# A change to a kernel

A Trainium2 kernel in Tile. Each change is traced through the code before it is run; then its result is given, and at the end why.

## The inputs

From the reference program:

~~~python
D_MODEL = 1024
BATCH = 1
SEQ = 512
DEPTH = 1
D_PLE = 256
EPS = 1e-6
GLA_HEADS = 4
GLA_DK = 64
GLA_DV = 128
GLA_LOWRANK = 16
GLA_TAU = 16.0
GLA_CHUNK = 64
GLA_QK = GLA_HEADS * GLA_DK
GLA_V = GLA_HEADS * GLA_DV
CONV_WIDTH = D_MODEL // 2
CONV_K = 3
D_MIX = GLA_V + CONV_WIDTH
IN_SPLIT_SIZES = (GLA_QK, GLA_QK, GLA_V, GLA_V, GLA_LOWRANK, CONV_WIDTH, CONV_WIDTH, CONV_WIDTH)
D_IN = sum(IN_SPLIT_SIZES)
IN_SPLIT_POINTS = tuple(int(c) for c in np.cumsum(IN_SPLIT_SIZES)[:-1])
N_GROUPS = 4
EXPERTS_PER_GROUP = 4
N_EXPERTS = N_GROUPS * EXPERTS_PER_GROUP
TOP_K = 2
D_EXPERT = D_MODEL // 2
kernel_name = "hymba_gla_shortconv_hiermoe_ple"
_drawn_inputs = setup_inputs
def setup_inputs(seed: int = 0) -> dict:
    key = jax.random.key(seed)
    ks = jax.random.split(key, 24)
    f32 = jnp.float32
    def nrm(k, shape, scale):
        return jax.random.normal(k, shape, f32) * scale
    def gain(k, shape):
        return 1.0 + 0.02 * jax.random.normal(k, shape, f32)
    L = DEPTH
    return {
        "x": nrm(ks[0], (BATCH, SEQ, D_MODEL), 1.0),
        "p": nrm(ks[1], (DEPTH, BATCH, SEQ, D_PLE), 1.0),
        "g_mix": gain(ks[2], (L, D_MODEL)),
        "w_in": nrm(ks[3], (L, D_MODEL, D_IN), D_MODEL ** -0.5),
        "w_gla_gate": nrm(ks[4], (L, GLA_LOWRANK, GLA_QK), GLA_LOWRANK ** -0.5),
        "b_gla_gate": nrm(ks[5], (L, GLA_QK), 0.1),
        "g_gla_out": gain(ks[6], (L, GLA_DV)),
        "w_conv": nrm(ks[7], (L, CONV_K, CONV_WIDTH), CONV_K ** -0.5),
        "w_out": nrm(ks[8], (L, D_MIX, D_MODEL), D_MIX ** -0.5),
        "g_moe": gain(ks[9], (L, D_MODEL)),
        "w_group": nrm(ks[10], (L, D_MODEL, N_GROUPS), D_MODEL ** -0.5),
        "b_group": nrm(ks[11], (L, N_GROUPS), 0.01),
        "w_router": nrm(ks[12], (L, D_MODEL, N_EXPERTS), D_MODEL ** -0.5),
        "b_router": nrm(ks[13], (L, N_EXPERTS), 0.01),
        "w_exp_gate": nrm(ks[14], (L, N_EXPERTS, D_MODEL, D_EXPERT), D_MODEL ** -0.5),
        "w_exp_up": nrm(ks[15], (L, N_EXPERTS, D_MODEL, D_EXPERT), D_MODEL ** -0.5),
        "w_exp_down": nrm(ks[16], (L, N_EXPERTS, D_EXPERT, D_MODEL), D_EXPERT ** -0.5),
        "g_ple": gain(ks[17], (L, D_MODEL)),
        "w_ple_gate": nrm(ks[18], (L, D_MODEL, D_MODEL), D_MODEL ** -0.5),
        "w_ple_proj": nrm(ks[19], (L, D_PLE, D_MODEL), D_PLE ** -0.5),
        "g_final": gain(ks[20], (D_MODEL,)),
    }
def setup_inputs(seed=0):
    import zlib
    import numpy as np
    out = dict(_drawn_inputs(seed))
    spreads = {}
    factors = {'b_gla_gate': 2.73,
     'g_gla_out': 5.081,
     'g_moe': 3.58,
     'b_group': 4.377,
     'b_router': 8.0,
     'g_ple': 8.0,
     'g_final': 2.952}
    for name, (base, spread) in spreads.items():
        noise = np.random.default_rng([zlib.crc32(name.encode()), seed]).standard_normal(out[name].shape)
        drawn = base * np.exp(spread * noise) if base else spread * noise
        out[name] = __import__('jax').numpy.asarray(drawn.astype(out[name].dtype))
    for name, factor in factors.items():
        out[name] = (out[name] * factor).astype(out[name].dtype)
    return out
~~~

## The kernel

This version passes the check below. Parts that the changes do not touch are left out, as marked.

~~~python
from contextlib import ExitStack
import concourse.bass as bass
import concourse.tile as tile
from concourse import mybir
from concourse.masks import make_identity
from concourse._compat import with_exitstack
F32 = mybir.dt.float32
F32R = mybir.dt.float32r
BF16 = mybir.dt.bfloat16
I32 = mybir.dt.int32
U8 = mybir.dt.uint8
AF = mybir.ActivationFunctionType
OP = mybir.AluOpType
AX = mybir.AxisListType
PSUM = bass.MemoryType.PSUM
P = 128
S = 512
D = 1024
NT = S // P
# ... lines 20 to 25 left out
NE = 16
# ... lines 27 to 32 left out
CAP = 96
# ... lines 34 to 44 left out
class Stream:
    def __init__(self, nc, pool, cap):
        self.nc, self.hl, self.cap, self.rest, self.held = nc, pool, cap, 0, []
        self.free, self.specs, self.loaded, self.ready, self.live = [], [], [], [], 0
    def add_slots(self, pool, n):
        self.free += [(pool, f"raw{i}") for i in range(n)]
        self.load()
    def add(self, src, r0, nk, c0, cn, c1=None, c1n=0, gain=None):
        self.specs.append((src, r0, nk, c0, cn, c1, c1n, gain))
    def slot(self, cols, dt=F32):
        at = self.free.pop(0)
        return at, at[0].tile([P, cols], dt, tag=at[1], name=at[1])
    def give(self, at):
        if len(self.held) < self.rest:
            self.held.append(at)
        else:
            while len(self.held) > self.rest:
                self.free.append(self.held.pop(0))
            self.free.append(at)
        self.load()
    def load(self, n=99, parts=1, eng=None):
        eng = eng or self.nc.sync
        while n and self.free and self.specs:
            n -= 1
            spec = self.specs.pop(0)
            if callable(spec):
                spec()
                continue
            src, r0, nk, c0, cn, c1, c1n, gain = spec
            w = cn + c1n
            at, raw = self.slot(nk * w)
            v = raw.rearrange("p (k c) -> p k c", k=nk)
            rows = src[r0:r0 + nk * P, :].rearrange("(k p) c -> p k c", p=P)
            for i in range(parts):
                ks = slice(nk // parts * i, nk // parts * (i + 1))
                eng.dma_start(v[:, ks, :cn], rows[:, ks, c0:c0 + cn])
                if c1n:
                    eng.dma_start(v[:, ks, cn:], rows[:, ks, c1:c1 + c1n])
            self.loaded += [(raw, nk // 2, w, 0, None, gain), (raw, nk // 2, w, 1, at, gain)]
    def split(self, hi=None, lo=None, eng=None, later=False):
        eng = eng or self.nc.vector
        raw, n, w, i, at, gain = self.loaded.pop(0)
# ... lines 87 to 91 left out
        if gain is None:
            self.nc.scalar.copy(hi, rw)
            los.append(lambda: eng.tensor_sub(lo, rw, hi.bitcast(F32)))
        else:
            for j in range(n):
                c_, g_ = slice(j * w, (j + 1) * w), gain[:, n * i + j:n * i + j + 1]
                self.nc.scalar.activation(hi[:, c_], rw[:, c_], AF.Copy, scale=g_)
                los.append(lambda c_=c_, g_=g_: eng.scalar_tensor_tensor(
                    lo[:, c_], rw[:, c_], g_, hi[:, c_].bitcast(F32), op0=OP.mult, op1=OP.subtract))
        self.ready.append([(hi[:, j * w:(j + 1) * w], lo[:, j * w:(j + 1) * w]) for j in range(n)])
# ... lines 102 to 123 left out
def hymba_layer(ctx, tc, x, p, g_mix, w_in, w_gla_gate, b_gla_gate, g_gla_out, w_conv, w_out,
# ... lines 125 to 129 left out
    ve, se, pe, ge, sy = nc.vector, nc.scalar, nc.tensor, nc.gpsimd, nc.sync
    ctx.enter_context(tc.manual_schedule())
    def pool(stack, name, bufs, **kw):
        return stack.enter_context(tc.tile_pool(name=name, bufs=bufs, **kw))
    consts = pool(ctx, "consts", 1)
    small = pool(ctx, "small", 4)
    ring = pool(ctx, "ring", 1)
    hlp = pool(ctx, "hlp", 6)
    ps = pool(ctx, "ps", 4, space=PSUM)
# ... lines 139 to 143 left out
        return ps.tile([P, HALF], F32, tag="mm", name=name)
    def aux_ps(name):
        return psa.tile([P, HALF], F32, tag="aux", name=name)
    def half(i):
        return slice(i * HALF, (i + 1) * HALF)
    def tok(t):
        return slice(t * P, (t + 1) * P)
    W = Stream(nc, hlp, 6)
    def add_columns(src, c0, c1=None, c1n=0, gain=None):
        for i in range(2):
            W.add(src, HALF * i, 4, c0, HALF, c1, c1n, gain if gain is None else gain[:, 4 * i:4 * i + 4])
    xt = [ring.tile([P, 2 * D], F32, tag=f"x{i}", name=f"xs{i}") for i in range(2)]
# ... lines 156 to 169 left out
    key = consts.tile([P, NT, NE], F32, name="key")
# ... lines 171 to 174 left out
    rtp = pool(ctx, "rtp", 2)
# ... lines 176 to 216 left out
    def load_x(t):
        for i in range(2):
            sy.dma_start(X(t)[:, half(i)], x[tok(t), half(i)])
# ... lines 220 to 227 left out
    se.preload_act_table_set("natural_log_exp_and_others")
    W.free += [(ring, f"raw{i}") for i in range(3)]
    W.load(1, 2)
    load_x(1)
    W.load(1, 2)
# ... lines 233 to 238 left out
    W.load()
# ... lines 240 to 265 left out
    def scale_in(t):
        junk, r = xn[t], rin[t]
        se.mul(junk[0], X(t)[:, half(0)], r)
        ve.tensor_scalar(junk[1], X(t)[:, half(1)], r, None, op0=OP.mult)
# ... lines 270 to 284 left out
        ve.tensor_tensor(mxo, mi, mj, op=OP.bitwise_xor)
        ve.tensor_tensor(mgt, mj, mi, op=OP.is_gt)
        ve.tensor_tensor(mxo, mxo, mgt, op=OP.mult)
# ... lines 288 to 302 left out
    def va_out(t, pp):
# ... lines 304 to 307 left out
        vt.append(v_)
# ... lines 309 to 353 left out
    def proj_steps(names, done):
        ws, dst = [], []
        def step(k):
            if k == 0:
                dst.extend(mm_ps(n_) for n_ in names)
            if k % 2 == 0:
                ws.extend(W.take())
# ... lines 361 to 371 left out
    def qk_out(c, pq):
        d_ = t2k(f"qkT{c}")
        if c < 2:
            se.mul(d_, pq, DK ** -0.5)
        else:
            se.copy(d_, pq)
        (qT if c < 2 else kT).append(d_)
# ... lines 379 to 383 left out
        se.activation(ab, pz, AF.Abs, bias=bgla[:, pr:pr + 1])
        ve.tensor_scalar(m, pz, bgla[:, pr:pr + 1], 0.0, op0=OP.add, op1=OP.min)
    def decay2(pr):
        ab, m = dc[pr]
        se.activation(ab, ab, AF.Exp, scale=-1.0)
        se.activation(ab, ab, AF.Ln, bias=ones[:, 0:1])
# ... lines 390 to 392 left out
        cum.append(cu)
# ... lines 394 to 398 left out
    qz = [[X(2 * i + pr)[:, half(1)].rearrange("p (c h t) -> p c h t", h=2, t=64) for pr in range(NP)]
# ... lines 400 to 411 left out
    scs = ring.tile([P, 2 * D], F32, tag="raw3", name="scs")
# ... lines 413 to 420 left out
    def lev_sub(b):
        fac[b] = []
        for pr in range(NP):
# ... lines 424 to 426 left out
            ge.tensor_tensor(fv[:, :, 0, :], ref, cv[:, :, 0, :], op=OP.subtract)
            ge.tensor_tensor(fv[:, :, 1, :], cv[:, :, 1, :], ref, op=OP.subtract)
            fac[b].append(Fq)
# ... lines 430 to 465 left out
    def state_exp(pr):
        e = txk(f"Ec{pr}")
        se.activation(e, cum[pr], AF.Exp, scale=1.0 / TAU)
        qE.append(e)
        kd = txk(f"kd{pr}")
        cv, kdv = (z.rearrange("p (c t) -> p c t", t=P)[:, :3] for z in (cum[pr], kd))
        ge.tensor_tensor(kdv, cv[:, :, P - 1:P].to_broadcast([P, 3, P]), cv, op=OP.subtract)
        se.activation(kdv, kdv, AF.Exp, scale=1.0 / TAU)
        kE.append(kdv)
    def state_mul(pr):
        e = qE[pr]
        El.append(mc.tile([P, NT], F32, name=f"el{pr}"))
# ... lines 478 to 489 left out
    def o_mm(c):
# ... lines 491 to 502 left out
        to.append(X(c)[:, half(1)])
# ... lines 504 to 523 left out
        se.activation(osq[c], pm, AF.Ln, scale=1.0 / DV, bias=epst)
        se.activation(osq[c], osq[c], AF.Exp, scale=-0.5)
    def o_out(c):
        ve.scalar_tensor_tensor(to[c], to[c], ggla, osq[c], op0=OP.mult, op1=OP.mult)
# ... lines 528 to 548 left out
    def c_out(i, pj):
        cT.append(X(i)[:, half(0)])
        se.copy(cT[i], pj)
    cus = []
    def u_out(i, pj):
        cus.append(mw.tile([P, S + 2], F32, tag="cu", name=f"cu{i}", bufs=4))
# ... lines 555 to 562 left out
    def y_tiles():
        y01["c"] = ring.tile([P, 2 * D], F32R, tag="raw3", name="yc01")
        y01["g"] = ring.tile([P, 2 * D], F32R, tag="raw4", name="yg01")
# ... lines 566 to 585 left out
    def g_out(i, pj):
        sgs.append(t2k(f"sg{i}"))
# ... lines 588 to 626 left out
    def keep(tiles, dt):
        tiles.append(W.slot(2 * D, dt))
    def read_p():
        at, pi = W.slot(NT * DPLE)
        pi = pi.rearrange("p (t c) -> p t c", t=NT)
        sy.dma_start(pi, p.rearrange("(t p) c -> p t c", p=P))
        pin.extend((at, pi))
    def p_tr(k):
# ... lines 635 to 641 left out
        pT.append((hh, hl))
# ... lines 643 to 645 left out
    def ple(j):
        i, k = divmod(j, 2)
        t, ci = divmod(i, 2)
        if j < 2:
            wp.extend(W.take())
        if k == 0:
            pps_[i] = mm_ps(f"pp{t}_{ci}")
        (xh, xl), (wh, wl) = pT[k], wp[k]
        for n, (a, b_) in enumerate(((xh, wh), (xh, wl), (xl, wh))):
            pe.matmul(pps_[i], a[:, tok(t)], b_[:, half(ci)], start=(k + n == 0), stop=(k == 1 and n == 2))
        if k:
            ple_out(i)
        if j == 15:
            W.done(2)
    def ple_out(i):
        t, ci = divmod(i, 2)
        prj_[t, ci] = prjs[t // 2][1][:, half(2 * (t % 2) + ci)]
# ... lines 663 to 665 left out
    for i in range(2):
        for t in range(NT):
            sy.dma_start(X(t)[:, half(i)], x[tok(t), half(i)])
    W.add_slots(ringb, 6)
    se.preload_act_table_set("natural_log_exp_and_others")
    wo = []
    def out_proj(t, ci, at=()):
        at = dict(at)
        pp = mm_ps(f"wo{t}_{ci}")
        for k in range(NK):
            if k in at:
                at[k]()
            if t == 0 and k % 2 == 0:
                wo.extend(W.take())
# ... lines 680 to 682 left out
        xv = X(t)[:, half(ci)]
# ... lines 684 to 686 left out
    rsm = rtp.tile([P, NT], F32, name="rsm", bufs=1)
    def x1_tr(t, i):
# ... lines 689 to 691 left out
        x1T[t, i] = mw.tile([P, HALF], F32, tag="cu", name=f"x1T{t}{i}", bufs=4)
        se.copy(x1T[t, i], pt)
    def square0(t):
        s2m[t] = small.tile([P, 2], F32, tag="s2", name=f"s2moe{t}")
        se.activation(junk[0], X(t)[:, half(0)], AF.Square, scale=D ** -0.5, accum_out=s2m[t][:, 0:1])
    def square1(t):
        v = X(t)[:, half(1)]
        ve.scalar_tensor_tensor(junk[1], v, 1.0 / D, v, op0=OP.mult, op1=OP.mult, accum_out=s2m[t][:, 1:2])
        m = small.tile([P, 1], F32, tag="ms", name=f"msmoe{t}")
        ve.scalar_tensor_tensor(m, s2m[t][:, 0:1], EPS, s2m[t][:, 1:2], op0=OP.add, op1=OP.add)
        ge.tensor_tensor(rsm[:, t:t + 1], m, neghalf, op=OP.pow)
    def gained(t, i):
        if t < 2:
            xg[t, i] = t2k(f"xg{t}_{i}")
        else:
            xg[t, i] = xg[t - 2, i]
        ve.tensor_mul(xg[t, i], X(t)[:, half(i)], gmoe[:, half(i)])
        sy.dma_start(xgd[tok(t), half(i)], xg[t, i])
    plog = {}
    def logits(t, ks=range(NK)):
        if 0 in ks:
            plog[t] = mm_ps(f"plog{t}")
        pl = plog[t]
        for k in ks:
            pe.matmul(pl[:, :20], x1T[t, k // 4][:, tok(k % 4)], wr[:, k, :], start=(k == 0), stop=(k == NK - 1))
        if NK - 1 in ks:
            ve.scalar_tensor_tensor(lg[:, t, :], pl[:, :20], rsm[:, t:t + 1], brt, op0=OP.mult, op1=OP.add)
    def route(t):
        lv_ = lg[:, t, :].rearrange("p (s j) -> p s j", j=4)
        one, two = lv_[:, :, :, None].to_broadcast([P, 5, 4, 4]), lv_[:, :, None, :].to_broadcast([P, 5, 4, 4])
        gt = rtp.tile([P, 5, 4, 4], F32, tag="gt", name=f"gt{t}")
        geq = rtp.tile([P, 5, 4, 4], F32, tag="geq", name=f"geq{t}")
        ve.tensor_tensor(gt, one, two, op=OP.is_gt)
        ve.tensor_tensor(geq, one, two, op=OP.is_ge)
        ve.copy_predicated(gt, later, geq)
        won = rtp.tile([P, 5, 4], F32, tag="won", name=f"won{t}")
        ve.tensor_reduce(won, gt, axis=AX.X, op=OP.add)
        og = ohg[:, t, :]
        ve.tensor_scalar(og, won[:, 0, :], 3.5, None, op0=OP.is_gt)
        ogb = og[:, :, None].to_broadcast([P, NG, EPG])
        ve.scalar_tensor_tensor(Aa[:, t], won[:, 1:5, :], 2.5, ogb, op0=OP.is_gt, op1=OP.mult)
        ve.scalar_tensor_tensor(Af[:, t], won[:, 1:5, :], 3.5, ogb, op0=OP.is_gt, op1=OP.mult)
    def rank(t):
        pr_ = mm_ps(f"prank{t}")
        av = Aa.rearrange("p t g e -> p t (g e)")
        for u in range(t + 1):
            pe.matmul(pr_[:, :NE], trib if u == t else onesb, av[:, u], start=(u == 0), stop=(u == t))
        ve.scalar_tensor_tensor(key[:, t], pr_[:, :NE], 1.0, av[:, t], op0=OP.add, op1=OP.mult)
        for e in range(2):
            ve.tensor_scalar(oh01[e][:, t, :], iota1, key[:, t, e:e + 1], None, op0=OP.is_equal)
    oh01 = [rtp.tile([P, NT, CAP], BF16, name=f"oh{i}", bufs=1) for i in range(2)]
    toki = rtp.tile([CAP, NE], I32, name="toki", bufs=1)
    rowi = rtp.tile([CAP, NE], I32, name="rowi", bufs=1)
    sw = rtp.tile([CAP, NE, 2], F32, name="sw", bufs=1)
    pslot = rtp.tile([P, 1], F32, name="pslot", bufs=1)
    ge.iota(pslot, pattern=[[0, 1]], base=S, channel_multiplier=1, allow_small_or_imprecise_dtypes=True)
    def slots(e, oh, vals, toki, rowi, sw, name, c0=0, c1=8, fill=False):
        pi = aux_ps(f"pslot{name}_{c0}")
        for t in range(NT):
            pe.matmul(pi[:CAP, c0:c1], oh[:, t, :], vals[:, t, e, c0:c1], start=(t == 0), stop=(t == NT - 1))
        if c0 == 0:
            sv = small.tile([CAP, 1], F32, tag="sv", name="sv" + name)
            ve.tensor_reduce(sv, pi[:CAP, 0:2], axis=AX.X, op=OP.add)
            if fill:
                ve.tensor_scalar(toki[:, e:e + 1], sv, OUT_OF_RANGE, S - 1.0, op0=OP.add, op1=OP.min)
            else:
                ve.tensor_scalar(toki[:, e:e + 1], sv, OUT_OF_RANGE, None, op0=OP.add)
            ve.tensor_scalar(rowi[:, e:e + 1], sv, OUT_OF_RANGE, pslot[:CAP], op0=OP.add, op1=OP.min)
        if c1 == 8:
            ve.tensor_reduce(sw[:, e], pi[:CAP, 2:8].rearrange("p (w j) -> p w j", j=3), axis=AX.X, op=OP.add)
    cmaxi = rtp.tile([P, 1], I32, name="cmaxi", bufs=1)
    cw = [rtp.tile([P, NT], F32, name=f"cw{i}", bufs=1) for i in range(2)]
    def fullest():
        cmax = rtp.tile([P, 1], F32, name="cmax", bufs=1)
        ve.tensor_reduce(cmax, pcnt[:, :NE], axis=AX.X, op=OP.max)
        ve.tensor_copy(cmaxi, cmax)
    wt = []
    sec = rtp.tile([P, NT, NE], BF16, name="sec", bufs=1)
    def weights():
        gl, el = lg[:, :, 0:4], lg[:, :, 4:20]
        gm = rtp.tile([P, NT], F32, name="gm", bufs=1)
        ve.tensor_reduce(gm, gl, axis=AX.X, op=OP.max)
        d_ = rtp.tile([P, NT, 4], F32, name="d_", bufs=1)
# ... lines 775 to 781 stand in the diff
        for m_, a_ in zip(m, (Af.rearrange("p t g e -> p t (g e)"), sec)):
            ve.tensor_tensor(s_, el, a_, op=OP.mult)
            ve.tensor_reduce(m_, s_, axis=AX.X, op=OP.add)
        ve.tensor_sub(m[1], m[1], m[0])
# ... lines 786 to 795 stand in the diff
        z_ = rtp.tile([P, NT], F32, name="z_", bufs=1)
        ve.tensor_reduce(z_, d_, axis=AX.X, op=OP.add)
        ve.scalar_tensor_tensor(z_, m[1], 1.0, z_, op0=OP.add, op1=OP.mult)
        ve.reciprocal(cw[0], z_)
        ve.tensor_mul(cw[1], cw[0], m[1])
        for d2, a_, c2 in ((c_, Af.rearrange("p t g e -> p t (g e)"), cw[0]), (s_, sec, cw[1])):
            ve.tensor_tensor(d2, a_, c2[:, :, None].to_broadcast([P, NT, NE]), op=OP.mult)
        ve.tensor_tensor(c_, c_, s_, op=OP.add)
        for j in range(2, 5):
            ve.tensor_copy(vals[:, :, :, j], c_)
            if j < 4:
                ve.tensor_tensor(c_, c_, vals[:, :, :, j], op=OP.subtract)
    pps = [mm_ps(f"wo{t}_0") for t in range(NT)]
    for k in range(NK):
        if k % 2 == 0:
            wo.extend(W.take())
        wh, wl = wo[k]
        for t in range(NT):
            for n, (a, b_) in enumerate(((yTh, wh), (yTh, wl), (yTl, wh))):
                pe.matmul(pps[t], a[k, t], b_, start=(k + n == 0), stop=(k == NK - 1 and n == 2))
        if k % 2:
            W.done()
            W.pump()
    for t in range(NT):
        xv = X(t)[:, half(0)]
        ve.tensor_add(xv, xv, pps[t])
    for t in range(NT):
        at = {1: lambda: (square0(t), x1_tr(t, 0), gained(t, 0))}
        if t:
            at[2] = lambda: (square1(t - 1), x1_tr(t - 1, 1))
            at[3] = lambda: logits(t - 1)
            at[4] = lambda: (route(t - 1), gained(t - 1, 1))
            at[6] = lambda: rank(t - 1)
        if t in (1, 2):
            at[5] = lambda: p_tr(t - 1)
        if t == NT - 1:
            at[7] = lambda: logits(t, range(4))
        out_proj(t, 1, at)
        if t == 3:
            for u in range(2):
                sy.dma_start(xd[tok(u)], X(u))
        if t == 1:
            W.give((ring, "raw3"))
            W.give((ring, "raw4"))
        W.pump()
    t = NT - 1
    W.done(4)
    lo0 = W.split(later=True)
    ple(0)
    x1_tr(t, 1)
    square1(t)
    gained(t, 1)
    for u in range(2, NT):
        sy.dma_start(xd[tok(u)], X(u))
    lo0()
    ple(1)
# ... lines 852 to 859 stand in the diff
    for e in range(2):
        slots(e, oh01[e], vals, toki, rowi, sw, f"{e}", 0, 2, fill=True)
    ve.tensor_tensor(sec, Aa.rearrange("p t g e -> p t (g e)"), Af.rearrange("p t g e -> p t (g e)"),
                     op=OP.subtract)
    pcnt = mm_ps("pcnt")
    for t in range(NT):
# ... lines 866 to 872 stand in the diff
    moe = ctx.enter_context(ExitStack())
    ohp = pool(moe, "ohp", 2, reuse_waits="tile")
    w2 = pool(moe, "w2", 3, reuse_waits="tile")
    xe = [mo.tile([P, D], F32, name=f"xe{i}") for i in range(2)]
    ye = [mo.tile([P, D], F32, name=f"ye{i}") for i in range(2)]
    def w2k(name, dt=F32):
        return w2.tile([P, HALF], dt, tag="w2", name=name)
    def one_hot(e, key, name, eng=ve):
        oh = ohp.tile([P, NT, CAP], BF16, tag="oh", name="oh" + name)
        for t in range(NT):
            eng.tensor_scalar(oh[:, t, :], iota1, key[:, t, e:e + 1], None, op0=OP.is_equal)
        return oh
    def gather(x_, idx):
        ge.indirect_dma_start(out=x_, out_offset=None, in_=xgd,
                              in_offset=bass.IndirectOffsetOnAxis(ap=idx, axis=0),
                              bounds_check=S - 1, oob_is_err=False)
    def col(t_, e):
        return t_[:, e:e + 1]
    def split_T(pt, name, n):
        hh, hl = (w2.tile([P, HALF if n > CAP else 4 * CAP], F32R, tag="xT", name=name + c_, bufs=10) for c_ in "hl")
        se.copy(hh[:, :4 * n], pt[:, :4 * n])
        ve.tensor_sub(hl[:, :4 * n], pt[:, :4 * n], hh[:, :4 * n].bitcast(F32))
        return [(hh[:, k * n:(k + 1) * n], hl[:, k * n:(k + 1) * n]) for k in range(4)]
    def transposed(src, name, n=CAP):
        pt = aux_ps("pt_" + name)
        for k in range(4):
            pe.transpose(pt[:, k * n:(k + 1) * n], src[:n, tok(k)], ident[:n, :n])
        return split_T(pt, name, n)
# ... lines 901 to 919 stand in the diff
            xh, xl = xT[k]
            for n, (a, b_) in enumerate(((xh, wh), (xh, wl), (xl, wh))):
                pe.matmul(dst, a, b_, start=(k + n == 0), stop=(k == nk - 1 and n == 2))
    def stream_mm(dst, xT, nk, then=(), ahead=True):
        then = dict(then)
        for h in range(nk // 2):
            mm3(dst, xT, W.take(), 2 * h, nk)
            W.done()
            if h in then:
                then[h]()
            if ahead:
                W.pump()
    def scatter(y_, idx):
        ge.indirect_dma_start(out=xd, out_offset=bass.IndirectOffsetOnAxis(ap=idx, axis=0), in_=y_, in_offset=None,
                              bounds_check=S + P - 1, oob_is_err=True, compute_op=OP.add)
    done = {0, 1}
    xTs, hTs, sgs, pgs, pus = {}, {}, {}, {}, {}
    def silu(e):
        sgs[e] = w2k(f"sg{e}")
        se.activation(sgs[e][:CAP], pgs[e][:CAP], AF.Silu, scale=sw[:, e, 1:2])
    def x_tr(e, i):
        if e < NE:
            xTs.setdefault(e, []).extend(transposed(xe[e % 2][:, half(i)], f"xT{e}_{i}"))
    def slots_oh(e):
        if e < NE and e not in oh:
            oh[e] = one_hot(e, key, f"{e}")
    def slots_mm(e):
        if e < NE and e not in done:
            done.add(e)
            slots(e, oh[e], vals, toki, rowi, sw, f"{e}", fill=(e < 4))
    def rows_of(e):
        if e < NE:
            gather(xe[e % 2][:CAP], col(toki, e))
    def times_up(e):
        ve.scalar_tensor_tensor(sgs[e][:CAP], pus[e][:CAP], sw[:, e, 1:2], sgs[e][:CAP], op0=OP.mult, op1=OP.mult)
    def h_tr(e):
        hTs[e] = transposed(sgs[e], f"hT{e}")
# ... lines 957 to 962 stand in the diff
                va_ = rt.tile([P, NT, 8], BF16, name="va_")
                ve.tensor_copy(va_, vals[:, :, bass.ds(ei, 1), :].rearrange("p t o c -> p t (o c)"))
                def product(dst, xT, w, c0, wks):
                    rows_ = w[0, bass.ds(ei, 1)].rearrange("o r c -> (o r) c")
                    for k in range(xT.shape[-1] // CAP):
                        wk = wks[k % len(wks)]
                        sy.dma_start(wk, rows_[k * P:(k + 1) * P, c0:c0 + HALF])
                        pe.matmul(dst, xT[:, k * CAP:(k + 1) * CAP], wk, start=(k == 0),
                                  stop=(k == xT.shape[-1] // CAP - 1))
                def turned(dst, src):
                    pt = aux_ps("pt_v")
                    for k in range(4):
                        pe.transpose(pt[:, k * CAP:(k + 1) * CAP], src[:, tok(k)], ident[:CAP, :CAP])
                    ve.tensor_copy(dst, pt[:, :4 * CAP])
                xr, xv, hv, yv = xe[free_x], ye[0][:, :8 * CAP], ye[0][:, :4 * CAP], ye[1][:CAP]
                sv, wa, wb = xr[:CAP, :HALF], xr[:, HALF:], ye[0][:, HALF:]
                with tc.For_i(1, -(-S // CAP), 1):
                    ve.tensor_scalar(ke, ke, float(-CAP), None, op0=OP.add)
                    tk, rw = rt.tile([CAP, 1], I32, name="tk"), rt.tile([CAP, 1], I32, name="rw")
                    wv = rt.tile([CAP, 1, 2], F32, name="wv")
                    slots(0, one_hot(0, ke[:, :, None], "v"), va_[:, :, None, :], tk, rw, wv, "v")
                    ge.memset(xr, 0.0)
                    gather(xr[:CAP], tk)
                    for i in range(2):
                        turned(xv[:, 4 * CAP * i:4 * CAP * (i + 1)], xr[:CAP, half(i)])
                    pgv, puv = mm_ps("pgv"), mm_ps("puv")
                    product(pgv[:CAP], xv, w_exp_gate, 0, [wa])
                    product(puv[:CAP], xv, w_exp_up, 0, [wa])
                    se.activation(sv, pgv[:CAP], AF.Silu, scale=wv[:, 0, 1:2])
                    ve.scalar_tensor_tensor(sv, puv[:CAP], wv[:, 0, 1:2], sv, op0=OP.mult, op1=OP.mult)
                    turned(hv, sv)
                    for ci in range(2):
                        pdv = mm_ps("pdv")
                        product(pdv[:CAP], hv, w_exp_down, HALF * ci, [wa, wb])
                        ve.tensor_scalar(yv[:, half(ci)], pdv[:CAP], wv[:, 0, 0:1], None, op0=OP.mult)
                    scatter(yv, rw)
    ohT = rt.tile([CAP, S], F32R, name="ohT")
    cwl = rt.tile([P, NT], F32, name="cwl")
    ohl = []
    def last_one_hot():
        ohl.append(w2.tile([P, 4 * CAP], F32, tag="xT", name="ohl", bufs=10))
        for t in range(NT):
            ve.tensor_scalar(ohl[0][:, t * CAP:(t + 1) * CAP], iota1, key[:, t, NE - 1:NE], None, op0=OP.is_equal)
    def last_one_hot_tr():
        pt = aux_ps("pt_ohl")
        for t in range(NT):
            pe.transpose(pt[:CAP, tok(t)], ohl[0][:, t * CAP:(t + 1) * CAP], ident)
        se.copy(ohT, pt[:CAP])
        a0, a1 = Af[:, :, NG - 1, EPG - 1], sec[:, :, NE - 1]
        c0 = rt.tile([P, NT], F32, name="cwl0")
        ve.tensor_mul(c0, cw[0], a0)
        ve.tensor_mul(cwl, cw[1], a1)
        ve.tensor_add(cwl, cwl, c0)
    def last_y(pd, ci):
        yh, yl = (yslot[0][1][:CAP, (2 * ci + i) * HALF:(2 * ci + i + 1) * HALF] for i in range(2))
        se.copy(yh, pd[:CAP])
        ylast.append((yh, yl))
        return lambda: ve.tensor_sub(yl, pd[:CAP], yh.bitcast(F32))
    def last_add(t, ci):
        pz = aux_ps(f"pz{t}_{ci}")
        for n, y_ in enumerate(ylast[ci]):
            pe.matmul(pz, ohT[:, tok(t)], y_, start=(n == 0), stop=(n == 1))
        x_ = X(t)[:, half(ci)]
        ve.scalar_tensor_tensor(x_, pz, cwl[:, t:t + 1], x_, op0=OP.mult, op1=OP.add)
    def read_x(t):
        if t % 2 == 0:
            xt[t // 2] = W.slot(2 * D)[1]
# ... lines 1030 to 1045 stand in the diff
        if e == 0:
            then = {0: lambda: (slots_mm(2), rows_of(2), slots_oh(3)), 1: lambda: x_tr(1, 0), 2: lambda: x_tr(1, 1),
                    3: lambda: (times_up(0), slots_mm(3), rows_of(3), slots_oh(4))}
        else:
            then = {3: lambda: (times_up(e), slots_oh(e + 4))}
        stream_mm(pus[e][:CAP], xTs[e], NK, then)
        pgs[e + 1] = mm_ps(f"pg{e + 1}")
        then = {1: lambda: h_tr(e), 3: lambda: silu(e + 1)}
        if e == NE - 2:
            then[3] = lambda: (silu(e + 1), se.preload_act_table_set("sigmoid_and_others"))
        stream_mm(pgs[e + 1][:CAP], xTs[e + 1], NK, then)
        for ci in range(2):
            pd = mm_ps(f"pd{e}_{ci}")
            y_ = ye[e % 2][:CAP, half(ci)]
            if ci == 0:
                first = last_one_hot if e == NE - 4 else lambda: slots_mm(e + 4)
                then = {0: first, 1: lambda: se.activation(y_, pd[:CAP], AF.Copy, scale=sw[:, e, 0:1])}
            else:
                then = {0: lambda: (x_tr(e + 2, 0), last_one_hot_tr() if e == NE - 4 else None),
                        1: lambda: (se.activation(y_, pd[:CAP], AF.Copy, scale=sw[:, e, 0:1]), x_tr(e + 2, 1), rows_of(e + 4))}
            stream_mm(pd[:CAP], hTs[e], 4, then, ahead=(e < NE - 2 or ci == 0))
        scatter(ye[e % 2][:CAP], col(rowi, e))
    e = NE - 1
    W.rest = 0
    W.cap = 6
    W.free += W.held
    W.held = []
    add_columns(w_ple_gate[0], 0, gain=cst[:, 31:39])
    W.specs[1:1] = [lambda: keep(yslot, F32R), lambda: read_x(0), lambda: read_x(1)]
    add_columns(w_ple_gate[0], HALF, gain=cst[:, 31:39])
    W.specs += [lambda: keep(hilo, F32R), lambda: keep(hilo, F32R), lambda: read_x(2), lambda: read_x(3)]
    W.specs.append(lambda: bcast(gmoe, g_final, D, sy))
    W.load()
    W.pump(2)
    pus[e] = mm_ps(f"pu{e}")
    stream_mm(pus[e][:CAP], xTs[e], NK, {3: lambda: times_up(e)}, ahead=False)
    W.pump(1)
    h_tr(e)
    W.pump(2)
    wq = [[], []]
    pds = [mm_ps(f"pd{e}_{ci}") for ci in range(2)]
    for ci in range(2):
        for h in range(2):
            mm3(pds[ci][:CAP], hTs[e], W.take(), 2 * h, 4)
        W.done(2)
    moe.close()
    f2 = pool(ctx, "f2", 11, reuse_waits="tile")
    def f2k(name, dt=F32):
        return f2.tile([P, HALF], dt, tag="f2", name=name)
    x2T, rp = {}, {}
    def x2_tr(t, ci, later=False):
        pt = aux_ps(f"px2_{t}_{ci}")
        for k in range(4):
            pe.transpose(pt[:, tok(k)], X(t)[:, ci * HALF + k * P:ci * HALF + (k + 1) * P], ident)
        hh, hl = f2k(f"x2h{t}_{ci}", F32R), f2k(f"x2l{t}_{ci}", F32R)
        se.copy(hh, pt)
        x2T.setdefault(t, []).extend((hh[:, tok(k)], hl[:, tok(k)]) for k in range(4))
        if later:
            return lambda: ve.tensor_sub(hl, pt, hh.bitcast(F32))
        ve.tensor_sub(hl, pt, hh.bitcast(F32))
    def norm_gate(t):
        junk = [(xe + ye)[t][:, half(i)] for i in range(2)]
        rp[t] = norm_rows(X(t)[:, :], junk, f"ple{t}")
    def gate(t, ci, at=()):
        at = dict(at)
        pg = mm_ps(f"pgate{t}_{ci}")
        for k in range(NK):
            if k in at:
                at[k]()
            mm3(pg, [None] * k + x2T[t][k:], wq[ci][k:k + 1], k, NK)
        sg = f2k(f"gate{t}_{ci}")
        se.activation(sg, pg, AF.Sigmoid, scale=rp[t])
        ve.tensor_mul(sg, sg, prj_[t, ci])
        x_ = X(t)[:, half(ci)]
        ve.tensor_add(x_, x_, sg)
    def final(t):
        j_ = (xe + ye)[t]
        r = norm_rows(X(t)[:, :], [j_[:, half(i)] for i in range(2)], f"fin{t}")
        for i in range(2):
            ve.scalar_tensor_tensor(j_[:, half(i)], X(t)[:, half(i)], r, gmoe[:, half(i)], op0=OP.mult, op1=OP.mult)
            sy.dma_start(out[tok(t), half(i)], j_[:, half(i)])
    wlo = [W.split(later=True)]
    ylo = last_y(pds[0], 0)
    wlo.append(W.split(later=True))
# ... lines 1130 to 1140 left out
    def second():
# ... lines 1142 to 1146 left out
        for h in range(2):
            wq[0].extend(W.take())
# ... lines 1149 to 1152 left out
    def more(h):
        if h < 2:
            W.pump(1)
            wq[1].extend(W.take())
        else:
            c_ = slice((h - 2) * D, (h - 1) * D)
            W.split(hilo[0][1][:, c_], hilo[1][1][:, c_])
            wq[1].extend(W.ready.pop(0))
    for t in range(NT):
        n = t + 1
        at = [{}, {}]
# ... lines 1164 to 1175 left out
    cols = (half(0), slice(HALF, HALF + 256), slice(HALF + 256, D))
    sq = small.tile([P, 4], F32, tag="sq", name="sq", bufs=1)
# ... lines 1178 to 1212 left out
def kernel(**inputs):
# ... lines 1214 to 1218 left out
    for name in _INS:
        a = _np.ascontiguousarray(inputs[name])
        arrays[f"in_{name}_dram"] = a
        args.append(nc.dram_tensor(f"in_{name}_dram", a.shape, mybir.dt.from_np(a.dtype), kind="ExternalInput").ap())
    for i, (shape, dtype) in enumerate(_OUTS):
        dt = mybir.dt.from_np(_np.dtype(dtype))
        args.append(nc.dram_tensor(f"out_{i}_dram", shape, dt, kind="ExternalOutput").ap())
# ... lines 1226 to 1229 left out
~~~

## The check

Each version is built for the chip and then run in the instruction-level simulator with its race detector on. The run must end, and the outputs must be finite and agree with the reference within bounds. A version can fail by a data race, a semaphore race, a deadlock, NaN or inf, wrong values, a read of memory that it has not written, or a refusal by the build. The simulator fills memory that was never written with NaN and refuses most reads of bytes that still belong to an earlier tile. Tile gives a tile its slot at its first write; tiles of one tag take their slots in the order in which the code first writes them, while other ready work may be reordered; a deadlock over slots is found when the kernel is built.

## Change 1, to the kernel above

~~~diff
--- before.py
+++ after.py
@@ -775,7 +775,7 @@
         ve.tensor_tensor(d_, gl, gm[:, :, None].to_broadcast([P, NT, 4]), op=OP.subtract)
         se.activation(d_, d_, AF.Exp)
         m = [rtp.tile([P, NT], F32, name=f"m{i}", bufs=1) for i in range(2)]
-        wt.extend((d_, m))
+        wt[:] = [d_, m]
         wt.append(rtp.tile([P, 5, 4, 4], F32, tag="gt", name="c_").rearrange("p a b c -> p (a b c)")[:, :NT * NE].rearrange("p (t e) -> p t e", t=NT))
         s_ = rtp.tile([P, 5, 4, 4], F32, tag="geq", name="s_").rearrange("p a b c -> p (a b c)")[:, :NT * NE].rearrange("p (t e) -> p t e", t=NT)
         wt.append(s_)
@@ -786,10 +786,12 @@
         se.activation(m[1], m[1], AF.Exp)
     def norms():
         r3 = rtp.tile([P, NT, 3], BF16, name="r3", bufs=1)
+        left = rtp.tile([P, NT], F32, name="left", bufs=1)
         for j in range(3):
-            ve.tensor_copy(r3[:, :, j], rsm)
+            src = left if j else rsm
+            ve.tensor_copy(r3[:, :, j], src)
             if j < 2:
-                ve.tensor_tensor(rsm, rsm, r3[:, :, j], op=OP.subtract)
+                ve.tensor_tensor(left, src, r3[:, :, j], op=OP.subtract)
         ve.tensor_copy(vals[:, :, :, 5:8], r3[:, :, None, :].to_broadcast([P, NT, NE, 3]))
     def weights2():
         d_, m, c_, s_ = wt
@@ -852,8 +854,11 @@
     ple(2)
     logits(t, range(4, NK))
     lo1 = W.split(later=True)
-    for j in range(3, 6):
-        ple(j)
+    with tc.block():
+        tc.mark_branch_hint_location("crowded", "LikelyTaken", engines=[
+            mybir.EngineType.PE, mybir.EngineType.SP, mybir.EngineType.DVE, mybir.EngineType.Activation])
+        for j in range(3, 6):
+            ple(j)
     route(t)
     rank(t)
     ple(6)
@@ -866,7 +871,6 @@
         pe.matmul(pcnt[:, :NE], onesb, Aa.rearrange("p t g e -> p t (g e)")[:, t], start=(t == 0), stop=(t == NT - 1))
     fullest()
     lo2 = W.split(later=True)
-    lo1()
     mx.close()
     mo = pool(ctx, "mo", 1, reuse_waits="tile")
     rt = pool(ctx, "rt", 1, reuse_waits="tile")
@@ -901,19 +905,6 @@
     x0 = ring.tile([P, 2 * D], F32, tag="x0", name="xe_0")
     gather(x0[:CAP, :D], col(toki, 0))
     gather(xe[1][:CAP], col(toki, 1))
-    W.free.append((ring, "x1"))
-    W.load()
-    for j in range(7, 11):
-        ple(j)
-    weights()
-    se.preload_act_table_set("silu_and_others")
-    norms()
-    lo2()
-    weights2()
-    with tc.block():
-        tc.mark_branch_hint_location("crowded", "LikelyTaken", engines=[mybir.EngineType.PE, mybir.EngineType.SP])
-        for j in range(11, 16):
-            ple(j)
     def mm3(dst, xT, ws, k0, nk):
         for i, (wh, wl) in enumerate(ws):
             k = k0 + i
@@ -957,6 +948,9 @@
     def overflow(free_x):
         many = nc.values_load(cmaxi[0:1, 0:1], min_val=0, max_val=S)
         with tc.If(many > CAP, preferred_fallthrough_block=True, label="crowded"):
+            weights()
+            norms()
+            weights2()
             with tc.For_i(0, NE, 1) as ei:
                 ke = rt.tile([P, NT], F32, name="ke")
                 ve.tensor_copy(ke, key[:, :, bass.ds(ei, 1)].rearrange("p t o -> p (t o)"))
@@ -1030,16 +1024,29 @@
         sy.dma_start(X(t), xd[tok(t)])
     yslot = []
     ylast = []
+    ple(7)
+    overflow(0)
+    W.free.append((ring, "x1"))
+    W.load()
+    for j in range(8, 11):
+        ple(j)
+    weights()
+    se.preload_act_table_set("silu_and_others")
+    norms()
+    weights2()
+    oh = {2: one_hot(2, key, "2", ve)}
+    lo1()
+    for j in range(11, 16):
+        ple(j)
+    xTs[0] = transposed(x0[:, half(0)], "xT0a") + transposed(x0[:, half(1)], "xT0b")
     for e in range(2):
         slots(e, oh01[e], vals, toki, rowi, sw, f"{e}", 2, 8)
-    overflow(0)
-    xTs[0] = transposed(x0[:, half(0)], "xT0a") + transposed(x0[:, half(1)], "xT0b")
+    lo2()
     W.give((ring, "x0"))
     W.give(pTt[0][0])
     pgs[0] = mm_ps("pg0")
     W.pump(1)
     stream_mm(pgs[0][:CAP], xTs[0], NK, {3: lambda: silu(0)})
-    oh = {2: one_hot(2, key, "2", ve)}
     for e in range(NE - 1):
         W.rest, W.cap = REST[e], CAPS[e]
         pus[e] = mm_ps(f"pu{e}")
~~~

### Trace

1. The hunks, in order.
 - `wt[:] = [d_, m]` replaces an `extend`; this is a Python list only.
 - `norms` gains `left`, an F32 `[P, NT]` tile in `rtp` with `bufs=1`, and stops writing `rsm`.
 - `ple(3..5)` goes inside `tc.block()` with the "crowded" hint, now for four engines.
 - `lo1()` is removed from before `mx.close()`.
 - The block of x1 load, `ple(7..15)`, `weights`, preload, `norms`, `lo2`, `weights2` and the old hint is removed from after the gathers.
 - The `If` body gains `weights(); norms(); weights2()`.
 - Before the expert loop, the order becomes `ple(7)`, `overflow(0)`, x1 load, `ple(8..10)`, weights, preload, norms, weights2, `oh[2]`, `lo1`, `ple(11..15)`, `xTs[0]`, `slots(…, 2, 8)`, `lo2`, gives, and the expert 0 stream.

2. Does the second `weights2` unpack correctly? `weights` is traced twice, once in the `If` and once after it. Each call sets `wt` to two items, then appends `c_` and `s_`, which makes four. `d_, m, c_, s_ = wt` unpacks four both times, and the second call refers only to the second call's tiles. An `extend` would have left eight items, so this edit is needed and sufficient.

3. Is `norms` the same arithmetic, and can it run twice? At j=0, `src` is `rsm`: r3[0] = bf16(rsm), left = rsm − r3[0]. At j=1, `src` is `left`: r3[1] = bf16(left), left = left − r3[1]. At j=2, r3[2] = bf16(left). These are the old three pieces. `left` is written at j=0 before it is read at j=1. The in-place subtract has equal input and output patterns, one F32 and one BF16 input as before, all SBUF on VectorE. `rsm` survives, so the crowded path and the common path split the same number. The old body, run twice, would have split a residue the second time; `left` closes that.

4. Are the other two functions repeatable? `weights` reads `lg`, `Af` and `sec` and writes `gm`, `d_`, `m`, `s_`. `weights2` writes `z_`, `cw`, `c_`, `s_` and `vals[..., 2:5]`. The destructive `c_ = c_ - vals` acts on a `c_` rebuilt by `ve.tensor_tensor(d2, a_, …)` in the same call. `d_` and `m` are rebuilt by `weights`. No printed line between the two runs changes `lg`, `Af`, `Aa` or `sec`, and of `key` `overflow` changes only `ke`, a copy. The second run therefore writes the same values.

5. Are the inputs ready before the `If`? `lg[:, 3]` comes from `logits(t, range(4, NK))`, `rsm[:, 3]` from `square1(t)`, and `Af` and `Aa` from `route(t)`. `sec` comes from the subtract before `pcnt`, and `cmaxi` from `fullest()`. All precede `overflow(0)`. Columns 0:2 of `vals` were already used by the early `slots(…, 0, 2)`.

6. Does the crowded body read all eight columns? `va_` copies `vals[:, :, ei, :]`, eight columns. Columns 2:5 come from `weights2` and 5:8 from `norms`, both now in the `If` before `For_i`. Without those calls the columns would be unwritten, because the outer calls now follow `overflow`. Closed by the three added lines.

7. Does code after the `If` depend on a branch not taken? `cw` is first written inside the `If`, but `weights2` after it writes `cw` and `vals` again unconditionally. `slots(e, oh01[e], …, 2, 8)` and `last_one_hot_tr` read only after that. On the fall-through path nothing unwritten is read. A first write inside the `If` of a tile declared outside also happens to `ye[0]` and `xe[0]`, whose slots stay valid afterwards.

8. Slots in `rtp`: `gm`, `d_`, `m0`, `m1`, `z_`, `r3` and `left` have one buffer each and two tiles each. The last reader of the first tile is inside the `If` (`vals` copy for `r3`, reduce for `d_`, `tensor_mul` for `m[1]`). The second tile's first write follows the `If`. No first-generation tile is read later, by step 2. `gt` and `geq` have two buffers; `route(3)`'s tiles are finished before `overflow`, and `c_`, `s_` are finished within each call. No cycle appears.

9. PSUM: is any accumulation left open across the `If`? `ple(6)` opens i=3 with k=0 and `ple(7)` closes it with k=1, and runs before `overflow`. `plog`, `prank` and `pcnt` are finished. Inside, `pgv`, `puv` and `pdv` use the four "mm" slots. After it, `ple(8)` opens i=4. The calls are 0, 1, 2, 3–5, 6, 7, 8–10, 11–15, each once. `ple(2)` opens i=1 before the new block and `ple(3)` closes it inside, on the same tile.

10. The delayed low halves. Does anything take a ready pair before its low half exists? `ple` takes only for j < 2, both done before `lo1` is formed. The next takes are in `stream_mm(pgs[0])`, after `lo1()` and `lo2()`. High-half copies still come from the two `split` calls, and the low order is still lo1 then lo2, so first writes per tag keep their order. No `pump` intervenes before `lo2()`. The raw release lines of `split` are left out. The order x1, `lo2`, x0, `pTt` is unchanged; `lo1()`, which stood before the x1 load, now runs behind it.

11. Do the late reads hit a closed pool? `lo1` now runs after `mx.close()`. It reads a raw slot and writes an `hlp` tile; `hlp` is on `ctx`. The printed raw slots come from `ring` and `ringb`. `lo2` is a read of the same kind after the close. `ringb`'s creation is not printed, but it feeds the later expert weights.

12. Gives and x1. The x1 load now follows `overflow`, which never touches `X(2)` or `X(3)`. The last reads of `x0` are the two `transposed` calls, and `W.give((ring, "x0"))` follows. `pTt[0][0]` is given after `ple(15)`. `overflow(0)` scratches `xe[0]` and `ye`, not `x0`, where expert 0's rows sit.

13. Activation tables. The body now runs `Exp` then `Silu`, and after the join `Exp` runs with either set active. The Trainium skill's ScalarE page says the back end puts a load before every activation that needs one, and the tables page says it places them per block. The silu preload follows the outer `weights()`, so `silu(0)` comes after it. No wrong table follows.

14. `oh[2]` moves ahead of expert 0's stream. "oh" has two buffers; the `If`'s own one-hots end inside it. `oh[2]` then `oh[3]` are first written in that order, and `oh[2]` is read by `slots_mm(2)` before `oh[4]` needs its slot. `one_hot(2, key, "2", ve)` is legal, as `ve` was the default.

15. The hint. There is one mark for the label, before its `If`, in a block that ends before the branch. PE, SP, DVE and Activation all execute work inside the body. A hint does not alter data. Whether the builder accepts these members is not printed; the names are the engines' internal ones.

16. Weighing. No race, unwritten read or slot cycle was found. The riskiest access is the crowded body's read of `vals` columns 2:8 ahead of the outer computation, closed by the calls at the top of the `If`; the repeat is made safe by `left` and `wt[:]`. What remains is the builder's view of the widened hint and of tiles reallocated after the `If`. The forecast is a pass.

Verdict before the run: it passes the check (chance of passing: 84 in 100).

### Result

The version passed the check. It also gave the right result on a Trainium2 chip.

## Why change 1 passed

A near version deadlocked:

~~~text
DeadlockException: Deadlock detected!
Tile pgv_2435 (needed by I-2335, BassTileConditionalBlock from kernel.py::950) is waiting for a slot of tag 'mm' of pool 'ps' (bufs=4); only 1 of that tag's slots is held (by pp1_1_2259), but this control-flow block can't start until as many are free as its body uses.
If the tiles on a line above must be live at the same time, raise bufs= for their tag or give some of them another tag.
  line 1232, in kernel: with tile.TileContext(nc) as tc:
~~~

From that version to this one:

~~~diff
--- before.py
+++ after.py
@@ -1025,8 +1025,9 @@
     yslot = []
     ylast = []
+    ple(7)
     overflow(0)
     W.free.append((ring, "x1"))
     W.load()
-    for j in range(7, 11):
+    for j in range(8, 11):
         ple(j)
     weights()
~~~

The `If` in `overflow` is scheduled as one block, and its body allocates `pgv`, `puv` and `pdv` (once per `ci`) from tag "mm" of `ps`, which has `bufs=4`. The message states the rule: the block "can't start until as many are free as its body uses". So an accumulator left open across the block can deadlock it.

`ple` opens a bank at even j (`pps_[i] = mm_ps(...)`) and finishes it at odd j through `ple_out(i)`. `ple(6)` opens i=3, which is t=1, ci=1: `pp1_1`. In the near version `overflow(0)` comes before `ple(7)`, which stands in the loop behind it. The block waits for the slot of `pp1_1`, whose last matmul and read are traced after the block. The message names exactly that: `pgv` waiting, one slot held by `pp1_1`.

The line `ple(7)` before `overflow(0)` keeps this version right: i=3 is closed first, and the loop starts at `ple(8)`, which opens i=4 behind the block. No "mm" tile is then open at the block. The message implies the body needs all four slots, since one held slot sufficed to block it; four allocations are printed.

The repeated `norms` is likely safe because `left` spares `rsm`; no run shows a version without it.

The trace in hindsight. The forecast was right. Step 9 decided it: it asked whether an accumulation stays open across the `If`, and closed it with `ple(7)` "and runs before `overflow`". It did not state that the block needs all its slots free before it starts; the message supplies that. Steps 10 and 11 rested partly on left-out lines of `split` and on the unprinted creation of `ringb`; step 15 left the builder's acceptance of the four hint engines open. The pass settles those for the build and the path run. The unpacking in step 2 happens while the kernel is built, whichever branch is later taken, so the pass bears it out. Whether the crowded branch was executed is not shown, so the repeated values in steps 3 and 4 rest on the code alone: not run, as far as the result tells.

To carry over. When a conditional block is moved among accumulation steps, list the PSUM tiles of its tag that stay open across it, and check that the remaining slots are enough for the block to start: here its body uses all four, so none may stay open.
